# A change to a kernel

A Trainium2 kernel in raw Bass. Each change is traced through the code before it is run; then its result is given, and at the end why.

## The inputs

From the reference program:

~~~python
D_MODEL = 1024
BATCH = 1
SEQ = 1024
DEPTH = 1
N_MEM = 256
DN_HEADS = 4
DN_HEAD_DIM = 128
DN_CONV = 4
DN_CHUNK = 64
SA_HEADS = 4
SA_HEAD_DIM = 64
SA_KV_RANK = 128
IDX_HEADS = 8
IDX_DIM = 64
IDX_TOPK_MAX = 256
QBLOCK = 128
MEM_HEADS = 4
MEM_HEAD_DIM = 64
DN_WIDTH = DN_HEADS * DN_HEAD_DIM
SA_WIDTH = SA_HEADS * SA_HEAD_DIM
MEM_WIDTH = MEM_HEADS * MEM_HEAD_DIM
MIX_WIDTH = DN_WIDTH + SA_WIDTH + MEM_WIDTH
IN_SPLITS = (
    DN_WIDTH, DN_WIDTH, DN_WIDTH, DN_WIDTH, DN_HEADS, DN_HEADS,
    SA_WIDTH, SA_KV_RANK, SA_WIDTH, IDX_HEADS * IDX_DIM, IDX_DIM, IDX_HEADS,
    MEM_WIDTH, MEM_WIDTH,
)
IN_WIDTH = sum(IN_SPLITS)
DEEPNORM_ALPHA = (2.0 * DEPTH) ** 0.25
DEEPNORM_BETA = (8.0 * DEPTH) ** -0.25
LN_EPS = 1e-5
RMS_EPS = 1e-6
kernel_name = 'hybrid_deltanet_dsa_memory_deepnorm'
_drawn_inputs = setup_inputs
def setup_inputs(seed: int = 0) -> dict:
    key = jax.random.key(seed)
    ks = jax.random.split(key, 14)
    nrm = jax.random.normal
    x = nrm(ks[0], (BATCH, SEQ, D_MODEL), jnp.float32)
    mem = nrm(ks[1], (BATCH, N_MEM, D_MODEL), jnp.float32)
    w_in = nrm(ks[2], (DEPTH, D_MODEL, IN_WIDTH), jnp.float32) * D_MODEL ** -0.5
    v0 = 2 * DN_WIDTH
    w_in = w_in.at[:, :, v0:v0 + DN_WIDTH].multiply(DEEPNORM_BETA)
    conv_w = nrm(ks[3], (DEPTH, DN_CONV, 3 * DN_WIDTH), jnp.float32) * DN_CONV ** -0.5
    dn_a_log = jnp.log(jax.random.uniform(ks[4], (DEPTH, DN_HEADS), jnp.float32, 1.0, 16.0))
    dt = jnp.exp(jax.random.uniform(ks[5], (DEPTH, DN_HEADS), jnp.float32,
                                    float(np.log(1e-3)), float(np.log(1e-1))))
    dn_dt_bias = dt + jnp.log(-jnp.expm1(-dt))
    dn_norm_w = 1.0 + 0.02 * nrm(ks[6], (DEPTH, DN_HEAD_DIM), jnp.float32)
    kv_norm_w = 1.0 + 0.02 * nrm(ks[7], (DEPTH, SA_KV_RANK), jnp.float32)
    w_uk = nrm(ks[8], (DEPTH, SA_HEADS, SA_KV_RANK, SA_HEAD_DIM), jnp.float32) * SA_KV_RANK ** -0.5
    w_uv = nrm(ks[9], (DEPTH, SA_HEADS, SA_KV_RANK, SA_HEAD_DIM), jnp.float32) * (SA_KV_RANK ** -0.5 * DEEPNORM_BETA)
    w_mem_kv = nrm(ks[10], (DEPTH, D_MODEL, 2 * MEM_WIDTH), jnp.float32) * D_MODEL ** -0.5
    w_mem_kv = w_mem_kv.at[:, :, MEM_WIDTH:].multiply(DEEPNORM_BETA)
    w_out = nrm(ks[11], (DEPTH, MIX_WIDTH, D_MODEL), jnp.float32) * (MIX_WIDTH ** -0.5 * DEEPNORM_BETA)
    ln_g = 1.0 + 0.02 * nrm(ks[12], (DEPTH, D_MODEL), jnp.float32)
    ln_b = 0.02 * nrm(ks[13], (DEPTH, D_MODEL), jnp.float32)
    return {'x': x, 'mem': mem, 'w_in': w_in, 'conv_w': conv_w, 'dn_a_log': dn_a_log,
            'dn_dt_bias': dn_dt_bias, 'dn_norm_w': dn_norm_w, 'kv_norm_w': kv_norm_w,
            'w_uk': w_uk, 'w_uv': w_uv, 'w_mem_kv': w_mem_kv, 'w_out': w_out,
            'ln_g': ln_g, 'ln_b': ln_b}
def setup_inputs(seed=0):
    import zlib
    import numpy as np
    out = dict(_drawn_inputs(seed))
    spreads = {}
    factors = {'mem': 6.608,
     'dn_a_log': 2.915,
     'dn_norm_w': 59.472,
     'kv_norm_w': 26.665,
     'w_uk': 2.796,
     'w_mem_kv': 5.886,
     'ln_g': 8.359,
     'ln_b': 7.939}
    for name, (base, spread) in spreads.items():
        noise = np.random.default_rng([zlib.crc32(name.encode()), seed]).standard_normal(out[name].shape)
        drawn = base * np.exp(spread * noise) if base else spread * noise
        out[name] = __import__('jax').numpy.asarray(drawn.astype(out[name].dtype))
    for name, factor in factors.items():
        out[name] = (out[name] * factor).astype(out[name].dtype)
    return out
~~~

## The kernel

This version passes the check below. Parts that the changes do not touch are left out, as marked.

~~~python
from contextlib import ExitStack
import numpy as np
import concourse.bass as bass
from concourse import mybir
P = 128
SEQ, DM = 1024, 1024
NB = SEQ // P
KT = DM // P
NMEM = 256
DNH, DND = 4, 128
SAH, SAD, RANK = 4, 64, 128
IXH, IXD = 8, 64
# ... lines 13 to 25 left out
FLOAT_BITS = 32
COUNT_GROUPS = ((7, 2), (6, 3), (5, 4))
NLEV = 7
BASE = 16
LEV0 = 4
# ... lines 31 to 36 left out
N_SLOTS = 3
BLOCK_ORDER = (3, 4, 2, 5, 1, 6, 0, 7)
SELECT_ORDER = (3, 4, 2, 5, 6, 7)
PLACE = {b: n for n, b in enumerate(BLOCK_ORDER)}
XS_W = SAH * (SEQ + P)
# ... lines 42 to 49 left out
AX = mybir.AxisListType.X
C_ID, C_TRI, C_NEG, C_CAUS, C_ONE, C_LEV, C_KT = 0, 128, 256, 384, 512, 640, 640 + (NLEV - LEV0) * 128
C_BIT = C_KT + SEQ
C_ALL = C_BIT + 32
def shape_constants():
# ... lines 55 to 61 left out
    for i in range(LEV0, NLEV):
        s = 1 << i
        at = C_LEV + (i - LEV0) * P
        c[:, at:at + P] = (p // (2 * s) == f // (2 * s)) & (p % (2 * s) < s) & (f % (2 * s) >= s)
    c[:, C_KT:C_BIT] = np.arange(SEQ)[None, :] - p - (SEQ - P)
# ... lines 67 to 71 left out
def score_at(b):
    return sum((i + 1) * P for i in range(2, b))
SCORE_W = score_at(NB)
# ... lines 75 to 85 stand in the diff
    def update():
        while due:
            add(due.pop(0))
    def select(n=1):
        done = 0
        while selection and done < n and not due:
# ... lines 92 to 98 stand in the diff
    add(("split", "ki"))
    for i in range(KT):
        add(("x", 0, i))
# ... lines 102 to 125 left out
    def part_of(h, part, second=(), fourth=()):
        units = [[("proj", h, part, t, s)] for t in range(2) for s in range(4)]
        units[1] = [*second, *units[1]]
        units[3] = [*fourth, *units[3]]
        if part < 2:
            units[3].append(("conv", h, part, 0))
            units[7].append(("conv", h, part, 1))
        return units
    def value_part(h, rest):
        taps = [("tap", h, t, j) for t in range(2) for j in range(4)]
        return [*part_of(h, 2), *[[*u, tap] for u, tap in zip(rest, taps)], [("silu", h, 2)], *rest[len(taps):]]
# ... lines 137 to 147 stand in the diff
    for unit in first_work:
        for u in unit:
# ... lines 150 to 169 stand in the diff
    def scores(b, h):
        return [("sc", b, h, c) for c in range(len(idx_chunks(b)))]
    def pair(kind, h, *rest):
        return [(kind, h, a, *rest) for a in range(2)]
    def keys_in(h):
        return [*pair("tok", h, 1), ("ksum", h)]
    def keys_scaled(h):
# ... lines 177 to 198 stand in the diff
                steps += [1.5, 1.5]
            if s == NLEV - 2 and more:
                steps += keys_in(after)
        steps += [1]
        for b in range(NB):
            if more:
# ... lines 205 to 211 stand in the diff
                steps += [("scanV", h, b), *scores(first_block, n), ("scanS", h, b), *(scores(first_block, 3) if b == NB - 1 else [])]
        if more:
# ... lines 214 to 220 stand in the diff
        units += [[] for _ in range(max(0, 5 - len(units)))]
        for k in range(b + 1):
            if k + 4 < len(units):
                units[k + 4].append(("lat", b, k))
            else:
                units.append([("lat", b, k)])
# ... lines 227 to 238 left out
    last = BLOCK_ORDER[-1]
    for n, b in enumerate(BLOCK_ORDER):
# ... lines 241 to 247 left out
        if nb is not None:
            at = [scores(nb, h) for h in range(SAH)]
# ... lines 250 to 253 left out
        if n == 1:
            before = half_out(prev, 0)
            after = half_out(prev, 1)
# ... lines 257 to 284 left out
        for unit in held[1:]:
            for e in unit:
# ... lines 287 to 293 stand in the diff
def group_of(e):
    k = e[0]
# ... lines 296 to 299 left out
    if k == "side":
        return f"side{e[1]}"
    return {"kiT": "ki", "kmT": "mk", "vm": "mv", "ckvT": "ckv"}.get(k)
def group_order(plan):
    return list(dict.fromkeys(g for g in map(group_of, plan) if g))
def with_splits(plan):
    groups = group_order(plan)
    steps, seen, used, late = [], set(), 0, []
# ... lines 308 to 351 left out
def group_columns():
    side = [OFF["qs"], OFF["qs"] + P, OFF["qm"], OFF["qm"] + P, *[OFF["za"] + i * P for i in range(4)],
# ... lines 354 to 359 left out
    for i, at in enumerate(side):
# ... lines 361 to 364 left out
def build(nc, x, x_t, mem_t, w_groups, conv_t, dn_a_log, dn_dt_bias, dn_norm_w, kv_norm_w, wuk_r, w_uv, wmem_t, wout_t,
          ln_g, ln_b, consts, side_q, side_z, side_mem, side_o, diag_u, diag_x, diag_y, out, plan=None):
    plan = plan or make_plan()
    ctx = ExitStack()
    with ctx:
# ... lines 370 to 373 left out
        def sem(name):
            return ctx.enter_context(nc.semaphore(name))
        cst = sb("cst", C_ALL)
        base = nc.sbuf_base
# ... lines 378 to 395 left out
        kmT = over("kmT", 2 * KT * (DM + P) + 8 * P + SEQ, 2 * NMEM)
        vm = over("vm", 2 * KT * (DM + P) + 8 * P + SEQ + 2 * NMEM, 2 * NMEM)
# ... lines 398 to 400 left out
        qkvT = sb("qkvT", 3 * SEQ)
# ... lines 402 to 414 left out
        arena = sb("arena", 24 * 512)
# ... lines 416 to 426 left out
        junk = sb("junk", 128)
# ... lines 428 to 440 left out
        sm = small[:, :].rearrange("p (b c) -> p b c", b=NB)
        qmTv = qmT[:, :].rearrange("p (i m t) -> p i m t", i=2, m=2)
        def keys_of(h):
            return kst_last[:, :] if h == SAH - 1 else kst_[:, h * SEQ:(h + 1) * SEQ]
        qkv = qkvT[:, :].rearrange("p (a t) -> p a t", a=3)
        q_odd = arena[:, :].rearrange("p (a c) -> p a c", a=2)[:, :, 11 * 512:12 * 512]
# ... lines 447 to 453 stand in the diff
        def key_scale(h):
# ... lines 455 to 460 stand in the diff
            return q_odd if part == 0 and h % 2 else qkv[:, part, :].rearrange("p (a c) -> p a c", a=2)
        def part_block(h, part, b):
# ... lines 463 to 465 left out
        R_KD = (4, 10)
        u_base, step_tmp = row(0, R_X)[0:LANES, 0:BASE * BASE], row(0, R_X)[0:LANES, BASE * BASE:BASE * BASE + BASE * BASE // 4]
        x_base, y_base = row(1, R_X)[0:LANES, 0:BASE * BASE], row(1, R_X)[0:LANES, BASE * BASE:2 * BASE * BASE]
# ... lines 469 to 477 left out
        def xs_of(b):
            at = 0 if PLACE[b] % 2 else XS_W - SAH * (b + 1) * P
# ... lines 480 to 502 left out
        css, crs = misc[:, 0:8], misc[:, 8:16]
# ... lines 504 to 513 left out
        ss_k, ln_k, rs_k, f_kb, f_kd = (hsc[:, 16 + 8 * i:24 + 8 * i] for i in range(5))
# ... lines 515 to 518 left out
        bank_of, use_of, count, uses = {}, {}, {k: 0 for k in pools}, [0] * 8
# ... lines 520 to 526 left out
        def ps(key):
            return banks[bank_of[key]]
# ... lines 529 to 534 left out
        def released(key):
            return released_sem[bank_of[key]], use_of[key]
        def fill_of(key):
            return filled_sem[bank_of[key]]
        def release_of(key):
            return released_sem[bank_of[key]]
        small_constants_set = sem("small_constants_set")
        gate_steps_by_dve = sem("gate_steps_by_dve")
        key_hi_ready = sem("key_hi_ready")
        query_hi_ready = sem("query_hi_ready")
        scores_summed = sem("scores_summed")
# ... lines 546 to 554 left out
        k_squares_ready = sem("k_squares_ready")
# ... lines 556 to 559 left out
        keys_scaled = sem("keys_scaled")
# ... lines 561 to 569 left out
        state_outputs_ready = sem("state_outputs_ready")
        k_squares_summed = sem("k_squares_summed")
        inverse_norms_ready = sem("inverse_norms_ready")
# ... lines 573 to 578 stand in the diff
        level_masked = sem("level_masked")
        x_hi_ready = sem("x_hi_ready")
        x_split = sem("x_split")
# ... lines 582 to 588 left out
        order = {}
        seen = {}
# ... lines 591 to 636 left out
        def raw(name):
            at, n = 2048 * (place_of[name] % N_SLOTS), 256 if name in ("mk", "mv") else P
            return ring[:, at:at + KT * n].rearrange("p (k n) -> p k n", k=KT)
        def w_lo(name):
            at = 2048 * (place_of[name] % N_SLOTS)
            return ring_r[:, at:at + 1024].rearrange("p (k n) -> p k n", k=KT)
        def w_hi(name):
            at = 2048 * (place_of[name] % N_SLOTS) + 1024
# ... lines 645 to 793 left out
        def _(pe):
            def group(dst, pairs):
# ... lines 796 to 798 left out
            def project(dst, name, t, chunks):
                for c in chunks:
                    hi, lo = w_hi(name)[:, c, :], w_lo(name)[:, c, :]
# ... lines 802 to 808 left out
            for e in plan:
# ... lines 810 to 838 left out
                elif k == "side":
                    g, t, s = e[1:]
                    key = e[:3]
                    if s == 0:
                        if t == 0:
                            pe.wait_ge(weights_split, order["split", group_of(e)])
# ... lines 845 to 849 left out
                elif k == "idx":
# ... lines 851 to 858 left out
                    lo, hi = idx_chunks(b)[c]
# ... lines 860 to 862 left out
                    group(ps(e)[:, 0:hi - lo], [(qb, khi[:, lo:hi]), (qb, klo[:, lo:hi])]).then_inc(fill_of(e), 1)
                elif k == "gate_sums":
                    if not first(e):
                        pe.wait_ge(*vacated(e))
                    pe.wait_ge(gate_steps_by_dve, 2)
                    nc.tensor.matmul(ps(e)[:, 0:32], tri, s_g, start=True, stop=True)
                    nc.tensor.matmul(ps(e)[:, 32:64], ones, s_g, start=True, stop=True).then_inc(fill_of(e), 1)
                elif k == "kmT":
# ... lines 871 to 874 left out
                    for m in range(2):
                        last = group(ps(e)[:, m * 256:(m + 1) * 256],
                                     [(raw("mk")[:, c, m * P:(m + 1) * P], memT[:, c, :]) for c in range(KT)])
                    last.then_inc(fill_of(e), 1)
                elif k == "vm":
# ... lines 880 to 882 left out
                    for m in range(2):
                        last = group(ps(e)[:, m * 256:(m + 1) * 256],
# ... lines 885 to 891 stand in the diff
                        last = tp(ps(e)[:, i * P:(i + 1) * P], sm[:, 4 * e[1] + i, 0:P])
                    last.then_inc(fill_of(e), 1)
                elif k == "kh":
# ... lines 895 to 900 left out
                elif k == "proj":
                    h, part, t, s = e[1:]
                    key = ("proj", h, part, t)
                    if s == 0:
                        if t == 0:
                            pe.wait_ge(weights_split, order["split", group_of(e)])
# ... lines 907 to 911 left out
                elif k == "tok":
                    h, a, part = e[1:]
                    if a == 0:
                        pe.wait_ge(silu_done, 3 * h + 1 + (1, 0, 2).index(part))
# ... lines 916 to 920 left out
                elif k == "KBT":
                    h, a = e[1:]
                    pe.wait_ge(*released(("tok", h, a, 1)))
                    if not first(e):
                        pe.wait_ge(*vacated(e))
                    for i in range(4):
                        last = tp(ps(e)[:, i * P:(i + 1) * P], blk(row(a, R_KB), i))
                    last.then_inc(fill_of(e), 1)
# ... lines 929 to 935 stand in the diff
                        col = h * NB + 4 * a + i
                        last = tp(ps(e)[:, i * P:(i + 1) * P], s_G[:, col:col + 1].broadcast_to([P, P]))
                    last.then_inc(fill_of(e), 1)
                elif k in ("U", "At"):
                    h, a = e[1:]
                    pe.wait_ge(*released(("KBT", h, a)))
# ... lines 942 to 947 left out
                elif k == "M":
                    h, a, s = e[1:]
                    pe.wait_ge(level_masked, 2 * N_MASKS * h + 2 * (s - LEV0) + a + 1)
                    if s == LEV0:
                        pe.wait_ge(x_base_loaded, 32 * (h + 1))
                        pe.wait_ge(*released(("At", h, a)))
# ... lines 954 to 960 left out
                elif k == "XY":
                    h, a, s = e[1:]
                    pe.wait_ge(*released(("M", h, a, s)))
# ... lines 964 to 976 left out
                elif k == "nw":
                    h, a = e[1:]
                    pe.wait_ge(*released(("XY", h, a, NLEV - 1)))
# ... lines 980 to 1013 left out
                elif k == "sc":
# ... lines 1015 to 1021 left out
                    lo, hi = idx_chunks(b)[c]
                    if not first(e):
                        pe.wait_ge(*vacated(e))
                    keys = keys_of(h)[:, lo:hi]
# ... lines 1026 to 1109 left out
        def _(dve):
            v = nc.vector
            dve_chain = ctx.enter_context(nc.semaphore("dve_chain"))
            steps = [0]
            def link(ins):
                steps[0] += 1
                ins.then_inc(dve_chain, 1)
                dve.wait_ge(dve_chain, steps[0])
# ... lines 1118 to 1121 left out
            def quad(ap):
                return ap.rearrange("p (b t) -> p b t", b=4)
# ... lines 1124 to 1127 left out
            def conv_tap(h, part, t, j):
                y = part_all(h, part)[:, t, :]
                at = 3 - j
# ... lines 1131 to 1138 left out
            def add_outputs(h, b):
# ... lines 1140 to 1149 left out
                last.then_inc(release_of(key), 1)
# ... lines 1151 to 1157 left out
            for e in plan:
                k = e[0]
                if k == "x":
                    t, c = e[1:]
                    dve.wait_ge(x_hi_ready, order[e])
                    v.tensor_tensor(x_lo[:, t, c, :], x_raw[:, t, c, :], x_hi[:, t, c, :].bitcast(F32), ALU.subtract).then_inc(x_split, 1)
                elif k == "low" and e[1][:3] != "out":
                    name = e[1]
                    dve.wait_ge(weights_hi_ready, order["split", e[1]])
                    v.tensor_tensor(w_lo(name), raw(name), w_hi(name).bitcast(F32), ALU.subtract).then_inc(weights_split, 1)
                elif k == "smallT":
                    dve.wait_ge(*filled(e))
                    v.tensor_copy(sm[:, :, P:P + 16], ps(e)[:, 0:NB * 16].rearrange("p (b c) -> p b c", b=NB)).then_inc(release_of(e), 1)
                elif k == "cTok":
                    dve.wait_ge(*filled(e))
                    v.tensor_copy(sm[:, 4 * e[1]:4 * e[1] + 4, 0:P], quad(ps(e)[:, :])).then_inc(release_of(e), 1)
                elif k == "wis":
                    dve.wait_ge(*released(("smallT",)))
                    link(v.tensor_scalar(wis, sm[:, :, 136:144], IXH ** -0.5, None, ALU.mult))
                elif k == "kiT":
                    cols = slice(e[1] * 512, (e[1] + 1) * 512)
                    dve.wait_ge(key_hi_ready, order[e])
                    v.tensor_tensor(klo[0:IXD, cols], ps(e)[0:IXD, :], khi[0:IXD, cols].bitcast(F32), ALU.subtract)
                    v.tensor_tensor(klo[IXD:P, cols], ps(e)[0:IXD, :], khi[0:IXD, cols].bitcast(F32), ALU.subtract)
                    v.tensor_copy(ki_raw[IXD:N_KI, cols], ps(e)[IXD:N_KI, :]).then_inc(release_of(e), 1)
                elif k == "qiT":
                    m, t = e[1:]
                    dve.wait_ge(query_hi_ready, order[e])
                    for odd in range(2):
                        hi = q2[0:64, 2 * m + odd, t * 512:(t + 1) * 512].bitcast(F32)
                        last = v.tensor_tensor(q2[64:128, 2 * m + odd, t * 512:(t + 1) * 512], ps(e)[64 * odd:64 * odd + 64, :], hi, ALU.subtract)
                    last.then_inc(release_of(e), 1)
                elif k == "side" and e[1] < 4 and e[3] == 3:
                    key = e[:3]
                    dve.wait_ge(*filled(key))
                    dve.wait_ge(side_stored, 16 * staged_at[e])
                    v.tensor_copy(stage[:, :], ps(key)[:, :]).then_inc(release_of(key), 1)
# ... lines 1195 to 1201 stand in the diff
                    if j == 0:
                        plain = hi - lo - (P if hi == (b + 1) * P else 0)
                        last = v.tensor_scalar(score[:, at + lo:at + lo + plain], r[:, 0:plain], w, None, ALU.mult)
                        if plain < hi - lo:
                            last = v.scalar_tensor_tensor(score[:, at + lo + plain:at + hi], r[:, plain:hi - lo], w,
                                                          cst[:, C_CAUS:C_CAUS + P], ALU.mult, ALU.add)
                    else:
                        dve.wait_ge(scores_summed, order[e] - 1)
                        last = v.scalar_tensor_tensor(score[:, at + lo:at + hi], r[:, 0:hi - lo], w,
                                                      score[:, at + lo:at + hi], ALU.mult, ALU.add)
                    last.then_inc(scores_summed, 1)
                elif k == "update":
                    it = e[1]
                    dve.wait_ge(keys_counted, N_SEL * (it + 1))
# ... lines 1216 to 1246 left out
                elif k == "reach":
# ... lines 1248 to 1250 left out
                    link(v.tensor_scalar(picked_above[:, 0:w], score[:, score_at(b):score_at(b + 1)], t_high[:, one], 0.0, ALU.is_ge, ALU.add,
                                         accum_out=n_low[:, one]))
                elif k == "threshold":
                    link(v.tensor_scalar(n_off, n_low, TOPK - 0.5, None, ALU.is_ge))
                    link(v.tensor_scalar(bit_kept, n_off, 0.5, None, ALU.is_lt))
                    link(v.tensor_tensor(t_high, t_high, n_off, ALU.mult))
                    link(v.tensor_tensor(t_low, t_low, bit_kept, ALU.mult))
                    link(v.tensor_tensor(candidate, t_high, t_low, ALU.add))
# ... lines 1259 to 1278 stand in the diff
                    v.tensor_copy(s_Gt, ps(e)[:, 32:64]).then_inc(release_of(e), 1)
                    dve.wait_ge(*released(e))
                    v.tensor_scalar(s_nG, s_G, -1.0, None, ALU.mult)
                    v.tensor_tensor(s_dG, s_Gt, s_G, ALU.subtract).then_inc(gate_steps_by_dve, 1)
                elif k == "cT" and e[1] == 1:
                    dve.wait_ge(*filled(e))
                    v.tensor_copy(c_half[1], ps(e)[:, :]).then_inc(release_of(e), 1)
                elif k == "kh":
                    m, t = e[1:]
                    dve.wait_ge(head_keys_hi_ready, order[e])
                    for odd in range(2):
                        h = 2 * m + odd
                        keys = keys_of(h)[:, t * 512:(t + 1) * 512]
                        last = v.scalar_tensor_tensor(keys[64:128, :], ps(e)[64 * odd:64 * odd + 64, :], key_scale(h), keys[0:64, :].bitcast(F32),
                                                      ALU.mult, ALU.subtract)
                    last.then_inc(release_of(e), 1)
                elif k == "conv":
# ... lines 1296 to 1301 left out
                    if t == 0 and part == 1 and h:
                        dve.wait_ge(*filled(("At", h - 1, 1)))
                    for j in range(4):
                        conv_tap(h, part, t, j)
                elif k == "tap":
                    h, t, j = e[1:]
                    if j == 0:
                        dve.wait_ge(*released(("proj", h, 2, t)))
                        if t == 0 and h:
                            dve.wait_ge(*filled(("tok", h - 1, 1, 2)))
# ... lines 1312 to 1326 stand in the diff
                        link(v.tensor_tensor(f_kd, rs_k, s_eD[:, hh], ALU.mult))
                    key = ("tok", h, a, 1)
                    qs_ = slice(4 * a, 4 * a + 4)
                    v.tensor_tensor(quad(row(a, R_KB)), quad(ps(key)[:, :]), bc(f_kb[:, qs_], P), ALU.mult).then_inc(keys_scaled, 1)
                    v.tensor_tensor(quad(row(a, R_KD[h % 2])), quad(ps(key)[:, :]), bc(f_kd[:, qs_], P), ALU.mult).then_inc(release_of(key), 1)
                elif k == "At":
                    h, a = e[1:]
                    scaled_by_decay(e, h, a, R_ATT)
                elif k == "tok" and e[3] == 2:
                    h, a, part = e[1:]
                    if a == 0:
                        for c in range(2):
                            dve.wait_ge(*released(("tok", h, c, 0)))
                            v.tensor_reduce(s_ssq[:, h * NB + 4 * c:h * NB + 4 * c + 4], quad(row(c, R_QSQ)), AX, ALU.add).then_inc(q_squares_summed, 1)
                    dve.wait_ge(q_squares_summed, 2 * h + a + 1)
                    dve.wait_ge(*filled(e))
                    cols = slice(h * NB + 4 * a, h * NB + 4 * a + 4)
# ... lines 1344 to 1349 stand in the diff
                    h, a = e[1:]
                    scaled_by_decay(e, h, a, R_U)
                elif k == "XY":
# ... lines 1353 to 1356 left out
                    if s < NLEV - 1:
# ... lines 1358 to 1360 left out
                    v.tensor_tensor(yh, yh, ps(e)[:, 256:512].rearrange(halves, t=w), ALU.subtract).then_inc(release_of(e), 1)
                elif k == "scanV":
# ... lines 1363 to 1365 left out
                    v.tensor_copy(vnew[:, (b % 2) * P:(b % 2 + 1) * P], ps(key)[:, 0:P]).then_inc(release_of(key), 1)
                elif k == "scanS":
                    h, b = e[1:]
                    if b < NB - 1:
# ... lines 1370 to 1377 left out
                        last.then_inc(release_of(key), 1)
# ... lines 1379 to 1409 left out
                elif k == "sc":
                    b, h, c = e[1:]
                    lo, hi = idx_chunks(b)[c]
# ... lines 1413 to 1452 left out
                elif k == "mixT":
# ... lines 1454 to 1459 left out
                    else:
                        v.tensor_tensor(quad(mixT[1]), quad(ps(e)[:, :]), gate, ALU.mult).then_inc(release_of(e), 1)
                elif k == "y" and e[3] == 3:
# ... lines 1463 to 1470 left out
                    v.scalar_tensor_tensor(yh, xres[:, i * 512:(i + 1) * 512], ALPHA, ps(e)[:, :], ALU.mult, ALU.add).then_inc(release_of(e), 1)
# ... lines 1472 to 1485 left out
        def _(act):
            sc = nc.scalar
            act_chain = ctx.enter_context(nc.semaphore("act_chain"))
            steps = [0]
            def link(ins):
                steps[0] += 1
                ins.then_inc(act_chain, 1)
                act.wait_ge(act_chain, steps[0])
            def copy(dst, src, scale=1.0):
                return sc.activation(dst, src, ACT.Copy, scale=scale)
            def square_output(h, b):
# ... lines 1497 to 1499 left out
                sc.activation(junk[:, :], o_head[:, b, :], ACT.Square,
                              accum_out=s_oss[:, b * 4 + h:b * 4 + h + 1]).then_inc(output_squares_ready, 1)
            silu_loaded = [False]
            def exp_ln_table():
                if silu_loaded[0]:
                    sc.preload_act_table_set("natural_log_exp_and_others")
                    silu_loaded[0] = False
            sc.preload_act_table_set("natural_log_exp_and_others")
            act.wait_ge(small_constants_set, 1)
            for e in plan:
# ... lines 1510 to 1516 stand in the diff
                    act.wait_ge(x_sem[t * KT // 2 + c // 2], 16)
                    copy(x_hi[:, t, c, :], x_raw[:, t, c, :]).then_inc(x_hi_ready, 1)
# ... lines 1519 to 1531 left out
                elif k == "ckvT":
                    act.wait_ge(*filled(e))
                    copy(ckv_raw[:, e[1] * 512:(e[1] + 1) * 512], ps(e)[:, :]).then_inc(release_of(e), 1)
# ... lines 1535 to 1540 left out
                elif k == "side" and e[1] >= 4 and e[3] == 3:
# ... lines 1542 to 1544 left out
                    sc.activation(stage[:, :], ps(key)[:, :], ACT.Silu).then_inc(release_of(key), 1)
                elif k in STAGED_MEM:
                    act.wait_ge(*filled(e))
                    if staged_at[e]:
                        act.wait_ge(side_stored, 16 * staged_at[e])
                    copy(stage[:, :], ps(e)[:, :]).then_inc(release_of(e), 1)
                elif k == "idx":
# ... lines 1552 to 1560 stand in the diff
                    if it == 0:
                        act.wait_ge(scores_summed, order["idx", b, IXH - 1, len(idx_chunks(b)) - 1])
                    else:
                        act.wait_ge(candidates_ready, it)
                    if order[e] > 2:
# ... lines 1566 to 1575 stand in the diff
                    link(sc.activation(s_neg, s_neg, ACT.Exp))
                    sc.activation(s_neg, s_neg, ACT.Ln, bias=one1)
                    link(sc.activation(crs, css, ACT.Ln, bias=eps_rms, scale=1.0 / RANK))
                    sc.activation(crs, crs, ACT.Exp, scale=-0.5).then_inc(gate_steps_by_act, 1)
                elif k == "gate_sums":
                    act.wait_ge(gate_steps_by_dve, 4)
                    sc.activation(s_eG, s_G, ACT.Exp)
                    sc.activation(s_eD, s_dG, ACT.Exp)
                    sc.activation(s_gl, s_Gt, ACT.Exp).then_inc(gate_steps_by_act, 1)
                elif k == "cT" and e[1] == 0:
                    act.wait_ge(*filled(e))
                    copy(c_half[0], ps(e)[:, :]).then_inc(release_of(e), 1)
                elif k == "kh":
                    m, t = e[1:]
                    act.wait_ge(*filled(e))
                    if m == 1:
                        act.wait_ge(conv_done, 6 * DNH)
# ... lines 1593 to 1596 left out
                elif k == "proj" and e[4] == 3:
# ... lines 1598 to 1603 left out
                    copy(hbuf[:, 3 + t * 512:3 + (t + 1) * 512], ps(key)[:, :]).then_inc(release_of(key), 1)
                elif k == "silu":
                    h, part = e[1:]
                    n = h * 3 + (1, 0, 2).index(part)
                    act.wait_ge(conv_done, 2 * n + 2)
                    sc.activation(part_all(h, part), part_all(h, part), ACT.Silu).then_inc(silu_done, 1)
                elif k == "tok" and e[3] == 1:
                    h, a = e[1:3]
# ... lines 1612 to 1618 stand in the diff
                    sc.activation(row(a, R_QSQ), ps(e)[:, :], ACT.Square).then_inc(release_of(e), 1)
                elif k == "knorm":
                    h = e[1]
                    act.wait_ge(k_squares_summed, 2 * h + 2)
                    link(sc.activation(ln_k, ss_k, ACT.Ln, bias=eps_rms))
                    sc.activation(rs_k, ln_k, ACT.Exp, scale=-0.5).then_inc(inverse_norms_ready, 1)
                elif k == "GB":
# ... lines 1626 to 1632 left out
                elif k == "KBT":
                    h, a = e[1:]
                    act.wait_ge(*filled(e))
                    copy(row(a, R_KBT), ps(e)[:, :]).then_inc(release_of(e), 1)
                elif k == "M":
                    h, a, s = e[1:]
                    act.wait_ge(*filled(e))
                    copy(row(a, R_M1), ps(e)[:, :]).then_inc(release_of(e), 1)
                elif k == "nw":
                    h, a = e[1:]
                    act.wait_ge(*filled(e))
                    copy(row(a, R_NW), ps(e)[:, :], -1.0).then_inc(release_of(e), 1)
# ... lines 1645 to 1653 left out
                elif k == "finals":
                    square_output(DNH - 1, NB - 1)
                    act.wait_ge(q_squares_summed, 2 * DNH)
                    link(sc.activation(s_f.rearrange("p (b h) -> p b h", h=DNH), s_ssq.rearrange("p (h b) -> p b h", h=DNH), ACT.Ln, bias=eps_rms))
                    sc.activation(s_f, s_f, ACT.Exp, scale=-0.5).then_inc(query_norms_ready, 1)
                    act.wait_ge(output_squares_scaled, 1)
                    link(sc.activation(s_orn, s_y, ACT.Ln))
                    sc.activation(s_orn, s_orn, ACT.Exp, scale=-0.5).then_inc(output_norms_ready, 1)
                elif k == "sc":
                    b, h, c = e[1:]
                    if c == len(idx_chunks(b)) - 1:
                        act.wait_ge(head_max_ready, SAH * PLACE[b] + h + 1)
                        p_ = xs_of(b)[:, h, :]
                        sc.activation(p_, p_, ACT.Exp, scale=SLOPES[h], bias=nmx[:, h:h + 1], accum_out=sums_of(PLACE[b])[:, h:h + 1]).then_inc(exps_ready, 1)
# ... lines 1668 to 1697 left out
        def _(pool):
            g = nc.gpsimd
            pool_chain = ctx.enter_context(nc.semaphore("pool_chain"))
            steps = [0]
            def link(ins):
                steps[0] += 1
                ins.then_inc(pool_chain, 1)
                pool.wait_ge(pool_chain, steps[0])
            def rep(ap, n):
                return ap.unsqueeze(1).broadcast_to([P, n, ap.shape[1]])
            def quad(ap):
                return ap.rearrange("p (b t) -> p b t", b=4)
# ... lines 1710 to 1805 left out
def kernel(**inputs):
# ... lines 1807 to 1814 left out
    for name, pieces in group_columns().items():
        at = 0
# ... lines 1817 to 1833 left out
    for name, a in laid.items():
        a = _np.ascontiguousarray(a)
        arrays[f"in_{name}"] = a
        args.append(nc.dram_tensor(f"in_{name}", a.shape, _mybir.dt.from_np(a.dtype), kind="ExternalInput").ap())
    for name, shape in (("side_q", (4, P, SEQ)), ("side_z", (KT, P, SEQ)), ("side_mem", (2, P, 2 * NMEM)), ("side_o", (NB, P, DNW)),
                        *((f"diag_{n}", (LANES * DIAG_ROW,)) for n in "uxy")):
        args.append(nc.dram_tensor(name, shape, _mybir.dt.float32, kind="Internal").ap())
    args.append(nc.dram_tensor("out_y", (1, SEQ, DM), _mybir.dt.float32, kind="ExternalOutput").ap())
# ... lines 1842 to 1844 left out
~~~

## The check

Each version is built for the chip and then run in the instruction-level simulator with its race detector on. The run must end, and the outputs must be finite and agree with the reference within bounds. A version can fail by a data race, a semaphore race, a deadlock, NaN or inf, wrong values, a read of memory that it has not written, or a refusal by the build. The simulator fills memory that was never written with NaN and refuses most reads of bytes that still belong to an earlier tile. The race detector takes semaphore waits and drains, with what follows from them, as order. Queue order serves between TensorE's matmuls and transposes, except in the row-tile case below; on another engine it does not order a compute instruction's write after an earlier compute instruction's read, whatever the distance. It also counts as data races, when nothing orders them, two engines on one PSUM bank and 32-partition quadrant, reads included; two matmuls from different row tiles of one tiling mode into one bank and quadrant; and two Pool instructions in which different Q7 cores both read or both write the same 16 partitions, the cores being counted from each operand's start partition. A wait on an engine's compute instruction covers its earlier compute instructions. Most reads of SBUF or PSUM bytes last written under another tensor's name are refused, padding included.

## Change 1, to the kernel above

~~~diff
--- before.py
+++ after.py
@@ -75,11 +75,13 @@
 N_SIDE_AHEAD = 16
 N_LAST_FILLED = 5
 LOW_BEHIND = 4
-SELECT_RATE = 0.82
+SELECT_RATE = 0.86
+QUIET = ("fill", 1.5, 0)
 def make_plan():
     plan = []
     add = plan.append
-    selection = [[("count", it, b) for b in group] for it in range(FLOAT_BITS) for group in COUNT_GROUPS]
+    selection = [[("count", 0, NB - 1)]]
+    selection += [[("count", it, b) for b in group] for it in range(1, FLOAT_BITS) for group in COUNT_GROUPS]
     selection += [[("reach", 7), ("reach", 2)], [("reach", 6), ("reach", 3)], [("reach", 5), ("reach", 4), ("threshold",)]]
     selection += [[("dm", b, i), ("dm", b, i + 1)] for b in SELECT_ORDER for i in (0, 2, 4)]
     due = []
@@ -92,7 +94,7 @@
             group = selection.pop(0)
             for e in group:
                 add(e)
-            if group[-1][0] == "count" and group[-1][2] == COUNT_GROUPS[-1][-1]:
+            if group[-1][0] == "count" and group[-1][2] == (COUNT_GROUPS[-1][-1] if group[-1][1] else NB - 1):
                 due.append(("update", group[-1][1]))
             done += 1
         return done
@@ -137,11 +139,20 @@
     def head(h, rest):
         return [*part_of(h, 1), *part_of(h, 0, [("silu", h, 1)]), [("silu", h, 0)], *value_part(h, rest)]
     side = [[("side", g, t, s)] for g in range(N_SIDE) for t in range(2) for s in range(4)]
-    first_work = [*part_of(0, 1), [("kmT",)], [("gates",)], *part_of(0, 0, [("silu", 0, 1)]), [("vm",)], [("gate_sums",)]]
+    add(("gate_inputs",))
+    keys, queries = part_of(0, 1), part_of(0, 0, [("silu", 0, 1)])
+    for i in range(4):
+        keys[2 * i + 1].append(("latent_squares", i))
+    queries[0].append(("gate_values",))
+    queries[3] += [("tok", 0, a, 1) for a in range(2)]
+    queries[6].append(("ksum", 0))
+    first_work = [*keys, [("kmT",)], [("gates",)], *queries, [("vm",)], [("silu", 0, 0)], [("gate_sums",)], [("knorm", 0)]]
     n_units = len(first_work)
     index_tiles = [("idx", b, j, c) for b in range(2, NB) for c in range(len(idx_chunks(b))) for j in range(IXH)]
     for i, e in enumerate(index_tiles):
         add(e)
+        if e[1] > 2 and e[2:] == (4, 0):
+            add(("count", 0, e[1] - 1))
         if (n_units - len(first_work)) * len(index_tiles) < n_units * (i + 1):
             for u in first_work.pop(0):
                 add(u)
@@ -150,20 +161,21 @@
             add(u)
     owed, silus = [0.0], [0]
     first_block = BLOCK_ORDER[0]
-    def woven(steps, todo):
-        whole, at, n_units = sum(s for s in steps if not isinstance(s, tuple)), 0, len(todo)
+    def woven(steps, todo, rate=SELECT_RATE):
+        steps = [s if isinstance(s, tuple) else ("fill", s, rate) for s in steps]
+        whole, at, n_units = sum(s[1] for s in steps if s[0] == "fill"), 0, len(todo)
         for s in steps:
-            if isinstance(s, tuple):
+            if s[0] != "fill":
                 add(s)
                 continue
-            at += s
-            owed[0] += SELECT_RATE
+            at += s[1]
+            owed[0] += s[2]
             update()
             while todo and n_units - len(todo) < n_units * at / whole:
                 for e in todo.pop(0):
                     add(e)
                     silus[0] += e[0] == "silu"
-            if silus[0] == 0:
+            if silus[0] == 0 and s[2]:
                 owed[0] -= select(int(owed[0] >= 1))
             silus[0] = 0
         assert not todo
@@ -177,22 +189,24 @@
         return [*pair("GB", h), ("KB", h, 0)], [("KB", h, 1)]
     def product(h):
         return [*pair("U", h), ("diag_out", h)]
-    ahead = [*keys_in(0), 1, ("knorm", 0), 1, *sum(keys_scaled(0), []), 1, 1, *pair("KBT", 0), 1, 1, *product(0), *[1] * 6, ("base", 0), *[1] * 6, ("diag_back", 0), 2]
-    woven(ahead, [[("silu", 0, 0)], *value_part(0, side[:N_SIDE_AHEAD])])
+    ahead = [*pair("GB", 0), 1, ("KB", 0, 0), ("KB", 0, 1), 1, 1, *pair("KBT", 0), 1, 1, *product(0), *[1] * 5, ("latent_scale",), ("base", 0), *[1] * 6, ("diag_back", 0), 2]
+    woven(ahead, value_part(0, side[:N_SIDE_AHEAD]))
     side = side[N_SIDE_AHEAD:]
     for h in range(DNH):
         more = h + 1 < DNH
         after = h + 1
         steps = [*pair("At", h), *pair("tok", h, 0), ("diag_load", h), 1, 1, *pair("tok", h, 2), 1, 1]
         for s in range(LEV0, NLEV):
-            steps += [*pair("M", h, s), 1.5, 1.5]
+            steps += [*pair("M", h, s), 1.5, QUIET if s == NLEV - 1 and more else 1.5]
             if not more and s < NLEV - 1:
                 steps += [("cT", s - LEV0)]
+            if not more and s > LEV0:
+                steps += [("kh", 0, s - LEV0 - 1)]
             if s == NLEV - 1 and more:
                 steps += [("knorm", after)]
             steps += pair("XY", h, s)
             if s == NLEV - 1 and more:
-                steps += [*keys_scaled(after)[0], 1.5, *keys_scaled(after)[1], *pair("nw", h), 1.5]
+                steps += [*keys_scaled(after)[0], QUIET, *keys_scaled(after)[1], *pair("nw", h), QUIET]
             elif s == NLEV - 1:
                 steps += [1.5, *pair("nw", h), 1.5]
             else:
@@ -205,7 +219,7 @@
                 steps += {1: pair("KBT", after), 2: product(after), 4: [("base", after)], 6: [("diag_back", after)]}.get(b, [])
             if more or b < N_LAST_FILLED:
                 if not more:
-                    steps += [[("q_first",)], [("kh", 0, 0)], [("kh", 0, 1)], [("kh", 1, 0)], [("kh", 1, 1), ("qsplit", first_block), ("qsplit", BLOCK_ORDER[1])]][b]
+                    steps += [[("q_first",)], [], [("kh", 1, 0)], [("kh", 1, 1)], [("qsplit", first_block), ("qsplit", BLOCK_ORDER[1])]][b]
                 steps += [("scanV", h, b), 1.2, ("scanS", h, b), 1]
             else:
                 n = b - N_LAST_FILLED
@@ -214,7 +228,7 @@
             work, side = head(after, side[:16]), side[16:]
         else:
             work, side = side, []
-        woven(steps, work)
+        woven(steps, work, SELECT_RATE if more else 1.0)
     def attention(b):
         units = [[("mpT", b, 0)], [("mpT", b, 1)], *[[("pT", b, k)] for k in range(b + 1)]]
         units[min(3, b + 2)].append(("rinv", b))
@@ -287,7 +301,9 @@
                 add(e)
     for e in [*sum(half_out(last, 1), []), ("rstd", last), ("ln", last)]:
         add(e)
-    assert plan.index(("At", DNH - 1, 1)) < plan.index(("reach", 7))
+    assert plan.index(("scanS", DNH - 2, NB - 1)) < plan.index(("reach", 7))
+    assert plan.index(("At", DNH - 1, 1)) < plan.index(("dm", SELECT_ORDER[0], 1))
+    assert plan.index(("tok", DNH - 1, 1, 2)) < plan.index(("dm", SELECT_ORDER[0], 2))
     assert all(plan.index(("At", h - 1, 1)) < plan.index(("conv", h, 1, 0)) for h in range(1, DNH))
     assert all(plan.index(("silu", h, 1)) < plan.index(("tok", h, 0, 1)) for h in range(DNH))
     return with_splits(plan)
@@ -447,7 +463,8 @@
         wis = wis_[:, :].rearrange("p (b j) -> p b j", b=NB)
         kvw, nrmw = rows[:, 0:128], rows[:, 128:129]
         alog, dtb = rows[:, 129:133], rows[:, 133:137]
-        rbuf = [arena[:, 6144 + i * 512:6656 + i * 512] for i in range(3)]
+        rbuf = [arena[:, at:at + 512] for at in (6144, 6656, 7168, 8704, 9216, 11776)]
+        latent_squares = qkvT[:, 2 * SEQ:3 * SEQ]
         memT = arena[:, 9728:11776].rearrange("p (k t) -> p k t", k=KT)
         ki_raw = qkvT[:, 0:SEQ]
         ckv_raw = qkvT[:, SEQ:2 * SEQ]
@@ -455,6 +472,8 @@
             return SAD ** -0.5 / SLOPES[h]
         def row(a, i):
             return arena[:, (12 * a + i) * 512:(12 * a + i + 1) * 512]
+        def key_squares(h, a):
+            return row(1, 3 + a) if h == 0 else row(a, R_KD[h % 2])
         def blk(ap, i):
             return ap[:, i * P:(i + 1) * P]
         def part_all(h, part):
@@ -573,6 +592,8 @@
         decays_ready = sem("decays_ready")
         exps_ready = sem("exps_ready")
         gate_steps_by_act = sem("gate_steps_by_act")
+        latents_scaled = sem("latents_scaled")
+        latents_squared = sem("latents_squared")
         output_norms_ready = sem("output_norms_ready")
         ln_rstd_ready = sem("ln_rstd_ready")
         ln_rstd_refined = sem("ln_rstd_refined")
@@ -885,7 +906,7 @@
                                      [(memT[:, c, m * P:(m + 1) * P], raw("mv")[:, c, :]) for c in range(KT)])
                     last.then_inc(fill_of(e), 1)
                 elif k == "cT":
-                    pe.wait_ge(gate_steps_by_dve, 3)
+                    pe.wait_ge(latents_scaled, 1)
                     if not first(e):
                         pe.wait_ge(*vacated(e))
                     for i in range(4):
@@ -929,7 +950,7 @@
                 elif k == "GB":
                     h, a = e[1:]
                     if (h, a) == (0, 0):
-                        pe.wait_ge(gate_steps_by_dve, 4)
+                        pe.wait_ge(gate_steps_by_dve, 3)
                     if not first(e):
                         pe.wait_ge(*vacated(e))
                     for i in range(4):
@@ -1195,7 +1216,7 @@
                 elif k == "idx":
                     b, j, c = e[1:]
                     lo, hi = idx_chunks(b)[c]
-                    r = rbuf[(order[e] - 1) % 3]
+                    r = rbuf[(order[e] - 1) % len(rbuf)]
                     at = score_at(b)
                     w = wis[:, b, j:j + 1]
                     dve.wait_ge(*released(e))
@@ -1259,20 +1280,24 @@
                     link(v.tensor_scalar(n_off, candidate, TINY, None, ALU.is_ge))
                     link(v.scalar_tensor_tensor(n_off, candidate, -TINY, n_off, ALU.is_le, ALU.add))
                     link(v.tensor_tensor(candidate, candidate, n_off, ALU.mult))
-                elif k == "gates":
+                elif k == "gate_inputs":
                     hb = "p (h b) -> p h b"
                     dve.wait_ge(r_sem, 64)
+                    dve.wait_ge(*released(("smallT",)))
                     link(v.tensor_tensor(s_y.rearrange(hb, h=4), sm[:, :, 132:136].rearrange("p b h -> p h b"), bc(dtb, NB), ALU.add))
                     link(v.tensor_scalar(s_neg, s_y, -1.0, None, ALU.mult))
                     v.tensor_tensor(s_neg, s_neg, s_y, ALU.min).then_inc(gate_steps_by_dve, 1)
+                elif k == "gate_values":
+                    hb = "p (h b) -> p h b"
                     dve.wait_ge(gate_steps_by_act, 1)
                     link(v.tensor_scalar(s_beta, s_beta, 1.0, None, ALU.add))
                     v.reciprocal(s_beta, s_beta)
                     link(v.scalar_tensor_tensor(s_y, s_y, 0.0, s_neg, ALU.max, ALU.add))
                     v.scalar_tensor_tensor(s_g.rearrange(hb, h=4), s_y.rearrange(hb, h=4), -1.0, bc(ealog, NB), ALU.mult, ALU.mult).then_inc(gate_steps_by_dve, 1)
+                elif k == "latent_scale":
                     for b in range(NB):
                         last = v.scalar_tensor_tensor(sm[:, b, 0:P], sm[:, b, 0:P], crs[:, b:b + 1], kvw, ALU.mult, ALU.mult)
-                    last.then_inc(gate_steps_by_dve, 1)
+                    last.then_inc(latents_scaled, 1)
                 elif k == "gate_sums":
                     dve.wait_ge(*filled(e))
                     v.tensor_copy(s_G, ps(e)[:, 0:32])
@@ -1312,15 +1337,14 @@
                     conv_tap(h, 2, t, j)
                 elif k == "ksum":
                     h = e[1]
-                    if h == 0:
-                        dve.wait_ge(scores_summed, seen["idx"])
-                        dve.wait_ge(gate_steps_by_act, 2)
                     for a in range(2):
                         dve.wait_ge(k_squares_ready, 2 * h + a + 1)
-                        v.tensor_reduce(ss_k[:, 4 * a:4 * a + 4], quad(row(a, R_KD[h % 2])), AX, ALU.add).then_inc(k_squares_summed, 1)
+                        v.tensor_reduce(ss_k[:, 4 * a:4 * a + 4], quad(key_squares(h, a)), AX, ALU.add).then_inc(k_squares_summed, 1)
                 elif k == "KB":
                     h, a = e[1:]
                     if a == 0:
+                        if h == 0:
+                            dve.wait_ge(gate_steps_by_act, 2)
                         hh = slice(h * NB, (h + 1) * NB)
                         dve.wait_ge(inverse_norms_ready, h + 1)
                         link(v.tensor_tensor(f_kb, rs_k, s_beta[:, hh], ALU.mult))
@@ -1344,6 +1368,8 @@
                     v.tensor_tensor(quad(row(a, R_VB)), quad(ps(e)[:, :]), bc(s_beta[:, cols], P), ALU.mult).then_inc(release_of(e), 1)
                 elif k == "GB":
                     h, a = e[1:]
+                    if (h, a) == (0, 0):
+                        dve.wait_ge(scores_summed, seen["idx"])
                     dve.wait_ge(*filled(e))
                     v.tensor_tensor(quad(row(a, R_DEC)), quad(ps(e)[:, :]), rep(cst[:, C_NEG:C_NEG + P], 4), ALU.add).then_inc(release_of(e), 1)
                 elif k == "U":
@@ -1510,7 +1536,7 @@
                 k = e[0]
                 if k in ("silu", "side"):
                     silu_loaded[0] = silu_loaded[0] or k == "silu" or e[1] >= 4 and e[3] == 3
-                elif k in ("gates", "knorm", "GB", "sc", "finals"):
+                elif k in ("gates", "gate_sums", "knorm", "GB", "sc", "finals"):
                     exp_ln_table()
                 if k == "x":
                     t, c = e[1:]
@@ -1552,9 +1578,9 @@
                     b, j, c = e[1:]
                     lo, hi = idx_chunks(b)[c]
                     act.wait_ge(*filled(e))
-                    if order[e] > 3:
-                        act.wait_ge(scores_summed, order[e] - 3)
-                    sc.activation(rbuf[(order[e] - 1) % 3][:, 0:hi - lo], ps(e)[:, 0:hi - lo], ACT.Relu, scale=IXD ** -0.5).then_inc(release_of(e), 1)
+                    if order[e] > len(rbuf):
+                        act.wait_ge(scores_summed, order[e] - len(rbuf))
+                    sc.activation(rbuf[(order[e] - 1) % len(rbuf)][:, 0:hi - lo], ps(e)[:, 0:hi - lo], ACT.Relu, scale=IXD ** -0.5).then_inc(release_of(e), 1)
                 elif k == "count":
                     it, b = e[1:]
                     w = (b + 1) * P
@@ -1566,10 +1592,13 @@
                         act.wait_ge(keys_counted, order[e] - 2)
                     sc.activation(signs[order[e] % 2][:, 0:w], score[:, score_at(b):score_at(b + 1)], ACT.Sign, scale=-1.0,
                                   bias=candidate[:, b - 2:b - 1], accum_out=n_low[:, b - 2:b - 1]).then_inc(keys_counted, 1)
+                elif k == "latent_squares":
+                    act.wait_ge(*released(("cTok", e[1] // 2)))
+                    for b in (2 * e[1], 2 * e[1] + 1):
+                        sc.activation(blk(latent_squares, b), sm[:, b, 0:P], ACT.Square, accum_out=css[:, b:b + 1]).then_inc(latents_squared, 1)
                 elif k == "gates":
                     act.wait_ge(gate_steps_by_dve, 1)
-                    for b in range(NB):
-                        link(sc.activation(junk[:, :], sm[:, b, 0:P], ACT.Square, accum_out=css[:, b:b + 1]))
+                    act.wait_ge(latents_squared, NB)
                     sc.activation(s_beta.rearrange("p (h b) -> p h b", h=4), sm[:, :, 128:132].rearrange("p b h -> p h b"), ACT.Exp, scale=-1.0)
                     act.wait_ge(r_sem, 64)
                     sc.activation(ealog, alog, ACT.Exp)
@@ -1612,7 +1641,7 @@
                     if h == 0:
                         act.wait_ge(diag_zeroed, 64)
                     act.wait_ge(*filled(e))
-                    sc.activation(row(a, R_KD[h % 2]), ps(e)[:, :], ACT.Square).then_inc(k_squares_ready, 1)
+                    sc.activation(key_squares(h, a), ps(e)[:, :], ACT.Square).then_inc(k_squares_ready, 1)
                 elif k == "tok" and e[3] == 0:
                     h, a = e[1:3]
                     act.wait_ge(*filled(e))
~~~

### Trace

1. Hunks in order.
 - Plan constants: `SELECT_RATE` 0.86, a new `QUIET`, and iteration 0 of `selection` reduced to `("count", 0, NB - 1)`.
 - `select`: the last-of-iteration test depends on the iteration.
 - First work: new events `gate_inputs`, `latent_squares`, `gate_values`. The `tok`, `ksum`, `silu` and `knorm` of head 0 move among the index tiles, and the counts of iteration 0 go between index tiles.
 - `woven`: per-step rates.
 - `ahead` and the head loop: `latent_scale` added, `kh` and `qsplit` moved, new asserts.
 - Buffers: six `rbuf` slots, `latent_squares` on `qkvT`, `key_squares(h, a)`.
 - Semaphores `latents_scaled` and `latents_squared` are new.
 - PE: `cT` waits `latents_scaled` 1; `GB` waits `gate_steps_by_dve` 3 instead of 4.
 - DVE: `idx` modulus; the `gates` block splits in three; `ksum` loses two waits; `KB` and `GB` gain one each.
 - ACT: exp/ln table for `gate_sums`; `idx` modulus; `latent_squares` event; `gates` waits `latents_squared`; `tok` writes `key_squares`.

2. Iteration 0 of the selection. Does the count still come to six? The index loop adds `("count", 0, e[1] - 1)` for `e[1]` 3 to 7, so b = 2 to 6, and `selection` adds b = 7. That is six per iteration, and `due.append(("update", 0))` fires at b = NB - 1. ACT waits on `scores_summed` at `order["idx", b, IXH - 1, ...]`. The count for b - 1 stands after tile (b, 4, 0), so every tile of b - 1 is earlier in the plan on PE, ACT and DVE. The wait can be met.

3. `rbuf` slots. They start at 6144, 6656, 7168, 8704, 9216 and 11776, that is 512-column rows 12, 13, 14, 17, 18 and 23. `memT` is 9728:11776, rows 19 to 22. `key_squares(0, a)` is `row(1, 3 + a)`, rows 15 and 16, columns 7680:8704. These are disjoint. Reuse: trip 7 writes slot 0 after `act.wait_ge(scores_summed, order[e] - len(rbuf))`, 7 - 6 = 1, which is trip 1's reader. On DVE the same modulus picks the slot. The arena ends at 24 * 512 = 12288 and slot 5 ends at 12288, in bounds. The values of `R_X` and the other row constants but `R_KD` are left out, as is the diagonal-zeroing code, so any overlap there stays undecided.

4. `latent_squares`. Is `sm` ready? Event i covers b = 2i and 2i + 1 and waits for `cTok` i // 2; `cTok` 0 writes b 0 to 3 and `cTok` 1 writes b 4 to 7. Each of the eight activations increments `latents_squared`, and `gates` on ACT waits for NB = 8, after all four events in `keys`. The scratch block `qkv` part 2 is next written by `("tap", 0, 0, 0)`, behind `released(("proj", 0, 2, 0))`, an increment by a later ACT copy. A wait on that instruction covers earlier ACT ones.

5. The split gates and their counts. Increments of `gate_steps_by_dve` in the old DVE code:
 - `s_neg` min: 1.
 - `s_g`: 2.
 - last latent scaling, `last.then_inc(gate_steps_by_dve, 1)`: 3.
 - `s_dG` in `gate_sums`: 4.

 After the change the third becomes `last.then_inc(latents_scaled, 1)`. The printed increments are then `gate_inputs` 1, `gate_values` 2, `gate_sums` 3.

6. Do all waits follow the new count? PE `gate_sums` waits for 2, which is `s_g`. PE `GB` was lowered from 4 to 3. PE `cT` went to `latents_scaled`. ACT `gates` waits for 1. ACT `gate_sums`, however, reads in the printed unchanged lines `act.wait_ge(gate_steps_by_dve, 4)`. No hunk covers it: the hunk at old 1566 stops at `sc.activation(ealog, alog, ACT.Exp)`, and the next ACT hunk begins at old 1612. The other hunk naming `gate_sums` on ACT only adds it to the `exp_ln_table()` tuple.

7. Could a fourth increment come from elsewhere? In the old code the four printed ones match the four thresholds 1, 2, 3, 4 exactly, and the `GB` wait at 4 stood for `s_dG`. A further increment would have to be in unprinted lines, and it would have made the old threshold pass before `s_G` was known ready, or arrive after it. No printed line shows one, and the diff adds none. So the semaphore stops at 3 and ACT halts at `gate_sums`.

8. Who depends on ACT there? `s_gl` is the activation with `.then_inc(gate_steps_by_act, 1)`, the second increment; the first is `crs` in `gates`. DVE at `KB` with h 0, a 0 waits `dve.wait_ge(gate_steps_by_act, 2)`, so DVE stops too. ACT is in order, so `("knorm", 0)`, the `GB` work and all later PSUM evacuations by ACT never issue. PE then stops on `vacated` waits. No engine can raise the semaphore to 4, so the stall has no exit.

9. Could the latent scaling be the missing increment through another path? `latent_scale` follows `KB` in `ahead` and increments only `latents_scaled`, so it adds nothing to `gate_steps_by_dve`.

10. Remaining places.
 - `ksum` lost the `scores_summed` wait, and head 0 now reads rows 15 and 16, outside the six slots; the first `GB` on DVE waits for `seen["idx"]` before `R_DEC` is written.
 - `latent_scale` reads `crs`, ordered by `gate_values` waiting `gate_steps_by_act` 1, and `kvw`, ordered by `r_sem` 64 in `gate_inputs`.
 - `gate_inputs` reads `sm` columns 132:136 behind `released(("smallT",))`.
 - The `QUIET` tuples carry rate 0, so `woven` fills without selecting.

 No earlier certain fault appears in these lines.

11. Weighing. The stale threshold 4 in ACT's `gate_sums` against three remaining increments is certain on every schedule and is met before head 0's keys are scaled. The unseen row constants leave a small doubt about an earlier race. The forecast is that the run will stop with ACT and DVE waiting for ever.

Verdict before the run: it deadlocks (chance of passing: 3 in 100).

### Result

The version deadlocked.

~~~text
DeadlockException: Deadlock detected!
simulate(): machine quiescent with 20 timeline(s) still parked — deadlock:
  Core 0: ACT is stuck at I-7158 (Activation, kernel.py:1611): gate_steps_by_dve (Sem117) is 3 and must be >= 4. Everything found on this core that adds to it has run; DVE I-5019 (TensorTensor, kernel.py:1307) is the last in program order.
  Core 0: PL is stuck at I-8532 (EventSemaph
~~~

## Trying a fix

Steps 5 to 7 found this. ACT I-7158 is the activation behind `gate_sums`' stale threshold; `gate_steps_by_dve` is 3, must be >= 4, and DVE I-5019 was its last increment. The PL line is cut. The repair must lower that wait to 3.

~~~diff
--- before.py
+++ after.py
@@ -1608,5 +1608,5 @@
                     sc.activation(crs, crs, ACT.Exp, scale=-0.5).then_inc(gate_steps_by_act, 1)
                 elif k == "gate_sums":
-                    act.wait_ge(gate_steps_by_dve, 4)
+                    act.wait_ge(gate_steps_by_dve, 3)
                     sc.activation(s_eG, s_G, ACT.Exp)
                     sc.activation(s_eD, s_dG, ACT.Exp)
~~~

The third increment now belongs to the `s_dG` subtraction, which follows the writes of `s_G` and `s_Gt`, so a wait for 3 covers all three inputs of ACT's exponentials and can be met. The latent scaling keeps its own semaphore, so `cT` is unaffected. The remaining risk is a fault that the early stop hid, such as a race over arena rows whose constants are left out, or a stale count in unprinted code. That risk is moderate. Chance of passing: 85 in 100.

The patched version deadlocked.

~~~text
DeadlockException: Deadlock detected!
simulate(): machine quiescent with 18 timeline(s) still parked — deadlock:
  Core 0: ACT waits for PE, PE waits for ACT.
  Core 0: ACT is stuck at I-8160 (Activation, kernel.py:1521): filled0 (Sem100) 
~~~

### A second try, on top of the first

The first fault is gone; another that it hid now shows. ACT I-8160 waits on `filled0` while PE waits for ACT; the text is cut there. Line 1521 is `copy`, likely serving `("kh", 0, 0)`. In head 3, `woven` has 32 side units over 34 fill: after the second 1.5 of level 5 (13), 13 units are placed, so a side tile is open with s = 0 only. `("cT", 1)` and the moved `("kh", 0, 0)` then follow. Likely they share two banks with `side`: `kh` needs the open tile's bank, freed by ACT only after its s = 3, later in PE's order. Before the change no open tile met two. The repair places `("kh", 0, 0)` after level 5's fills (16 units, none open), still ahead of the scan.

~~~diff
--- before.py
+++ after.py
@@ -201,6 +201,6 @@
             if not more and s < NLEV - 1:
                 steps += [("cT", s - LEV0)]
-            if not more and s > LEV0:
-                steps += [("kh", 0, s - LEV0 - 1)]
+            if not more and s == NLEV - 1:
+                steps += [("kh", 0, 1)]
             if s == NLEV - 1 and more:
                 steps += [("knorm", after)]
@@ -214,4 +214,6 @@
             if s == NLEV - 2 and more:
                 steps += keys_in(after)
+            elif s == NLEV - 2:
+                steps += [("kh", 0, 0)]
         steps += [1]
         for b in range(NB):
~~~

With 16 units placed, the fourth side tile is complete, so `("kh", 0, 0)` meets no open tile. `("kh", 0, 1)` falls after 18 units and `("kh", 1, 0)` after 26, one in each open tile; `("kh", 1, 1)` follows unit 28, with none open. The fills are unchanged, so the selection keeps its places. The two-bank reading rests on left-out lines, and the early key writes might still race with unseen buffers, which leaves a moderate doubt. Chance of passing: 80 in 100.

The patched version passed the check.

The runs show each edit to be needed: the threshold alone moved ACT past `gate_sums` to a second deadlock, and the move of `("kh", 0, 0)` ended that. The patch cures both, though not run on a chip. The two-bank sharing is a guess, and "32 side units" rests on `N_SIDE`, left out. One `kh` runs somewhat later than intended; moving `("cT", 1)` before level 5's `M` pair would likely serve too, if the guess holds, but that was not run.

## Why change 1 failed

A wait above the sum of all increments never passes. In the original kernel ACT's wait in `gate_sums` was met because latent scaling supplied the extra increment. A chip would hang too; the Trainium skill's page on debugging hangs lists an unsatisfiable semaphore wait as a cause.

The second rule concerns PSUM banks. A tile filled over several events holds its bank until the engine that empties it has done so, after the last of them. If the plan gives that bank to another tile in between, PE waits for a release that depends on matmuls later in its own queue, and that wait cannot end.

Before the change the `kh` events stood among the scan steps, where the placement of the side units likely left no more than one such tile inside an open one. The bank pools are left out, so this account is likely rather than shown; the passing run agrees with it.

The trace in hindsight. Steps 5 to 7 decided the first fault. The message settles step 7's doubt about an unprinted fourth increment.

Step 8 is false in where DVE stops: "DVE at `KB` with h 0, a 0 waits `dve.wait_ge(gate_steps_by_act, 2)`, so DVE stops too". In the order of the printed `add` calls, `gate_sums` and `knorm` leave `first_work` on different index tiles, so an `idx` tile follows `gate_sums`. DVE's `dve.wait_ge(*released(e))` for it needs the Relu that ACT never issues, so DVE likely stops there, before `KB`; `with_splits` is partly left out. The outcome is unchanged.

Step 1 is false in listing `qsplit` as moved: both `qsplit` events still stand at `b` 4, and only `("kh", 1, 1)` left their list. It rightly names the moved `kh` events, but no later step checks them against the side units that `woven` places around them, and the second deadlock lay there.

Step 3 left the row constants open; the patched version shows no race there in the simulator.

To carry over. When a change moves one increment of a shared counting semaphore to a new semaphore, recount the remaining increments and check the threshold of every wait on the old one, on every engine, including lines the diff leaves alone. When it moves an event that takes a PSUM bank, check which tiles are still being filled at the new place.
